# A change to a kernel

A Trainium2 kernel in Tile. Each change is traced through the code before it is run; then its result is given, and at the end why.

## The inputs

From the reference program:

~~~python
D_MODEL = 1024
BATCH = 1
SEQ = 1024
DEPTH = 1
D_FF = 2816
DN_HEADS = 8
DN_DK = 128
DN_DV = 128
CONV_K = 4
CHUNK = 64
SA_HEADS = 8
SA_DH = 128
Q_RANK = 256
KV_RANK = 256
IDX_HEADS = 8
IDX_DIM = 64
TOPK_MAX = 256
Q_BLOCK = 128
REL_BUCKETS = 32
REL_MAX_DIST = 128
EPS = 1e-6
DN_QK_W = DN_HEADS * DN_DK
DN_V_W = DN_HEADS * DN_DV
SA_W = SA_HEADS * SA_DH
IN_SPLITS = (2 * DN_QK_W + DN_V_W,
             DN_V_W,
             DN_HEADS,
             DN_HEADS,
             Q_RANK,
             KV_RANK,
             IDX_DIM,
             IDX_HEADS,
             D_MODEL,
             D_MODEL)
IN_WIDTH = sum(IN_SPLITS)
kernel_name = "hybrid_gdn_dsa_macaron_block"
_first_inputs = setup_inputs
_narrow_inputs = setup_inputs
~~~

The reference program's inputs, by name, type and shape:

~~~text
x: float32 [1, 1024, 1024]
ffn1_norm: float32 [1, 1024]
ffn1_wg: float32 [1, 1024, 2816]
ffn1_wu: float32 [1, 1024, 2816]
ffn1_wd: float32 [1, 2816, 1024]
mix_norm: float32 [1, 1024]
w_in: float32 [1, 1024, 6744]
conv_w: float32 [1, 4, 3072]
a_log: float32 [1, 8]
dt_bias: float32 [1, 8]
dn_out_norm: float32 [1, 128]
q_norm: float32 [1, 256]
kv_norm: float32 [1, 256]
w_uq: float32 [1, 256, 1024]
w_uk: float32 [1, 256, 8, 128]
w_uv: float32 [1, 256, 8, 128]
w_iq: float32 [1, 256, 512]
idx_k_g: float32 [1, 64]
idx_k_b: float32 [1, 64]
rel_bias: float32 [32, 8]
w_o: float32 [1, 1024, 1024]
ffn2_norm: float32 [1, 1024]
ffn2_wg: float32 [1, 1024, 2816]
ffn2_wu: float32 [1, 1024, 2816]
ffn2_wd: float32 [1, 2816, 1024]
final_norm: float32 [1024]
~~~

## The kernel

This version passes the check below. Parts that the changes do not touch are left out, as marked.

~~~python
import math
from contextlib import ExitStack
import concourse.bass as bass
import concourse.tile as tile
from concourse import mybir
from concourse.bass import ds, ts
from concourse.masks import make_identity
from concourse._compat import with_exitstack
F32 = mybir.dt.float32
F32R = mybir.dt.float32r
BF16 = mybir.dt.bfloat16
I32 = mybir.dt.int32
# ... lines 13 to 17 left out
P = 128
D = 1024
S = 1024
NK = D // P
NT = S // P
D_FF = 2816
NF = D_FF // P
H = 8
C = 64
# ... lines 27 to 29 left out
BUCKETS = 32
MAX_DIST = 128
EPS = 1e-6
QSCALE = 128.0 ** -0.5
WSCALE = (8.0 ** -0.5) * (64.0 ** -0.5)
COL_Z = 3072
COL_S = 4096
COL_GA = 4696
COL_GB = 5720
NEAR = 383
BEYOND = -3.2e38
# ... lines 41 to 47 stand in the diff
    def tile(self, shape, dtype, name, tag):
        banks = self.names[tag]
        i = banks[self.turn[tag] % len(banks)]
        self.turn[tag] += 1
        return self.pool.tile(shape, dtype, name=name, tag=f"bank{i}", bufs=1)
class Layer:
    def __init__(self, ctx, tc, I, out, dbg=None):
        self.ctx, self.tc, self.nc, self.I, self.out = ctx, tc, tc.nc, I, out
        self.dbg = dbg or {}
        nc = self.nc
        self.const = self.pool(ctx, "const", 1)
        self.dram = ctx.enter_context(tc.tile_pool(name="dram", bufs=1, space=DRAM))
        self.stat = self.pool(ctx, "stat", 2)
        self.wp = self.pool(ctx, "w", 1)
        self.psum = self.pool(ctx, "psum", 1, space=PSUM)
        self.ident = self.const.tile([P, P], F32, name="ident")
        make_identity(nc, self.ident)
        self.ones = self.const.tile([P, P], F32, name="ones")
        nc.vector.memset(self.ones, 1.0)
    def pool(self, ctx, name, bufs, side="left", **kw):
        return ctx.enter_context(self.tc.tile_pool(name=name, bufs=bufs, side=side, reuse_waits="tile", **kw))
# ... lines 69 to 72 left out
    def rsqrt(self, a, n):
        nc = self.nc
        shape = list(a.shape)
        y = self.stat.tile(shape, F32, name="rs_y", tag=f"rs_y{n}", bufs=2)
        t = self.stat.tile(shape, F32, name="rs_t", tag=f"rs_t{n}", bufs=1)
        nc.vector.tensor_single_scalar(t.bitcast(I32), a.bitcast(I32), 1, ALU.arith_shift_right)
        nc.vector.tensor_scalar(y.bitcast(I32), t.bitcast(I32), -1.0, float(0x5F3759DF), ALU.mult, ALU.add)
        for _ in range(3):
            nc.vector.scalar_tensor_tensor(t, y, -0.5, y, ALU.mult, ALU.mult)
            nc.vector.tensor_mul(t, t, a)
            nc.vector.scalar_tensor_tensor(y, t, 1.5, y, ALU.add, ALU.mult)
        return y
    def split(self, raw, hi, lo, engine="vector"):
        self.nc.scalar.copy(hi, raw)
        if engine == "vector":
            self.nc.vector.tensor_sub(lo, raw, hi)
        else:
            self.nc.gpsimd.tensor_sub(lo, raw, hi)
        return hi, lo
    def slot(self, tag, n=D, dtype=F32):
        t = self.wp.tile([P, D], dtype, name=tag, tag=tag, bufs=2 if tag == "w_raw" else 3)
        return t[:, 0:n] if n < D else t
    def weights(self, srcs, k, f, engine="vector"):
        v = lambda t: t.rearrange("p (k f) -> p k f", k=k)
        raw = v(self.slot("w_raw", k * f))
        c = 0
        for src in srcs:
            n = src.shape[-1]
            self.nc.sync.dma_start(raw[:, :, c:c + n], src)
            c += n
        hi, lo = (v(self.slot(t, k * f, F32R)) for t in ("w_hi", "w_lo"))
        return self.split(raw, hi, lo, engine)
    def mm3(self, ps, wh, wl, rh, rl, first, last):
        mm = self.nc.tensor.matmul
        mm(ps, lhsT=wh, rhs=rh, start=first, stop=False)
        mm(ps, lhsT=wh, rhs=rl, start=False, stop=False)
        mm(ps, lhsT=wl, rhs=rh, start=False, stop=last)
    def show(self, name, ap):
# ... lines 111 to 124 stand in the diff
        nc.vector.tensor_mul(dg, self.ident[:, None, :].to_broadcast([P, 4, P]), r[:, :, None].to_broadcast([P, 4, P]))
# ... lines 126 to 138 stand in the diff
            self.acc = pool.tile([P, 512], F32, name="n_acc", tag="n_acc", bufs=1)
            nc.scalar.activation(self.acc, self.xT[0][h], AF.Square)
            return
# ... lines 142 to 148 stand in the diff
        for t in range(4):
# ... lines 150 to 215 stand in the diff
        self.kvg = self.column(I["kv_norm"][0], 2, "kvg")
        self.dng = self.column(I["dn_out_norm"][0], 1, "dng")
        nc.vector.tensor_scalar_mul(self.dng, self.dng, 0.25)
        self.ikg = cp.tile([P, 1], F32, name="ikg")
        self.ikb = cp.tile([P, 1], F32, name="ikb")
        for t, n in ((self.ikg, "idx_k_g"), (self.ikb, "idx_k_b")):
            for i in range(2):
                nc.sync.dma_start(t[64 * i:64 * i + 64], I[n].rearrange("o d -> d o"))
        cw_rows = cp.tile([96, P], F32, name="cw_rows")
        nc.sync.dma_start(cw_rows, I["conv_w"][0].rearrange("j (c p) -> (j c) p", p=P))
        self.cw = cp.tile([P, 96], F32, name="cw")
        self.alog = cp.tile([P, H], F32, name="alog")
        nc.sync.dma_start(self.alog, I["a_log"].partition_broadcast(P).rearrange("p o h -> p (o h)"))
        self.dtb = cp.tile([P, H], F32, name="dtb")
        nc.sync.dma_start(self.dtb, I["dt_bias"].partition_broadcast(P).rearrange("p o h -> p (o h)"))
        self.eal = cp.tile([P, H], F32, name="eal")
        nc.scalar.activation(self.eal, self.alog, AF.Exp)
        self.same = cp.tile([P, P], F32, name="same")
        nc.gpsimd.memset(self.same, 0.0)
        nc.gpsimd.memset(self.same[0:64, 0:64], 1.0)
        nc.gpsimd.memset(self.same[64:128, 64:128], 1.0)
        self.upto = cp.tile([P, P], F32, name="upto")
        nc.gpsimd.affine_select(out=self.upto, in_=self.same, pattern=[[1, P]], compare_op=ALU.is_ge, fill=0.0, base=0,
                                channel_multiplier=-1)
        self.firsts = cp.tile([P, 2, P], F32, name="firsts")
        nc.gpsimd.memset(self.firsts, 0.0)
        nc.gpsimd.memset(self.firsts[0:64, 0, :], 1.0)
        nc.gpsimd.memset(self.firsts[64:128, 1, :], 1.0)
        self.tri = cp.tile([P, 64], F32, name="tri")
        full = cp.tile([P, P], F32, name="full")
        nc.gpsimd.memset(full, 0.0)
        nc.gpsimd.affine_select(out=full, in_=full, pattern=[[1, P]], compare_op=ALU.is_ge, fill=FAR, base=0, channel_multiplier=-1)
        nc.gpsimd.tensor_copy(self.tri[0:64], full[0:64, 0:64])
        nc.gpsimd.tensor_copy(self.tri[64:128], full[64:128, 64:128])
        self.cw_rows = cw_rows
    def mix_consts_pe(self, ps, tag):
        nc = self.nc
        pt = ps.tile([P, 512], F32, name="cw_ps", tag=tag)
        nc.tensor.transpose(pt[:, 0:96], self.cw_rows, self.ident[0:96, 0:96])
        nc.vector.tensor_copy(self.cw, pt[:, 0:96])
    def near_bias(self, pool, ps, tag):
        nc, I = self.nc, self.I
        rb = self.const.tile([BUCKETS, H], F32, name="rb")
        far = self.const.tile([BUCKETS, H], F32, name="far")
        nc.sync.dma_start(rb, I["rel_bias"])
        nc.sync.dma_start(far, I["rel_bias"][BUCKETS - 1].partition_broadcast(BUCKETS))
        nc.vector.tensor_sub(rb, rb, far)
        oh = pool.tile([BUCKETS, 384], F32, name="oh", tag="n_t", bufs=2)
        nc.sync.dma_start(oh, I["bucket_of"])
        pf = ps.tile([P, 512], F32, name="pf", tag=tag)
        nc.tensor.matmul(pf[0:H, 0:384], lhsT=rb, rhs=oh, start=True, stop=True)
        fs = pool.tile([H, 384], F32, name="fs", tag="n_t", bufs=2)
        nc.vector.tensor_copy(fs, pf[0:H, 0:384])
        row = self.dram.tile([H, 384], F32, name="nb_row")
        nc.sync.dma_start(row, fs)
        wide = self.dram.tile([H, P * 384], F32, name="nb_wide")
        for h in range(H):
            nc.sync.dma_start(wide[h].rearrange("(p f) -> p f", f=384), row[h].partition_broadcast(P))
        self.near_wide = wide
# ... lines 275 to 279 left out
    def small_proj(self, keep, idx, tmp, dec, ps, fill):
# ... lines 281 to 287 left out
        raw = [[(tmp, idx)[c // 2].tile([P, 512], F32, name=f"sp_r{c}{h}", tag=f"sp_r{c}{h}") for h in range(2)] for c in range(4)]
# ... lines 289 to 291 left out
        for h in range(2):
            f = tmp.tile([88, 512], F32, name="sp_l", tag="sp_l", bufs=2)
            nc.scalar.copy(f, rest[h][0:88])
            pt = ps.tile([P, 4, P], F32, name="pt", tag="t")
# ... lines 296 to 303 left out
        for c in range(4):
            pp = self.gemm(ps, self.columns((COL_S + 16 + c * P,)), ("ug", "gu")[c % 2])
# ... lines 306 to 316 left out
        B = [P, 4, 64]
# ... lines 318 to 330 left out
        pst = ps.tile([P, 512], F32, name="sp_ps", tag="t")
# ... lines 332 to 340 left out
        for grp in range(2):
            for h in range(2):
                prb = self.spread(r3[:, 8 * grp + 4 * h:8 * grp + 4 * h + 4], tmp, ps, "t")
# ... lines 344 to 352 left out
            if grp == 0:
                for h in range(2):
# ... lines 355 to 358 left out
                    pt = ps.tile([P, 512], F32, name="pt", tag="t")
# ... lines 360 to 369 left out
    def index_queries(self, tmp, ps, cqr, fill):
        nc = self.nc
        wh, wl = self.weights([self.I["w_iq"][0].rearrange("(k p) f -> p k f", p=P)], 2, 512)
# ... lines 373 to 388 left out
    def scores(self, b, pool, tmp, ps, qs):
        nc = self.nc
        W = (b + 1) * P
        sc = pool.tile([P, W], F32, name=f"sc{b}", tag=f"sc{b}")
        for hd in range(NB_IDX):
            for n0 in range(0, W, 512):
                n = min(512, W - n0)
                pd = ps.tile([P, 512], F32, name="pd", tag="d")
# ... lines 397 to 417 left out
    def pick(self, sc, p):
# ... lines 419 to 423 left out
        def t(name, dtype=F32, w=n):
            return p.tile([P, w], dtype, name="pk_" + name)
        m, cand, flip, keep, inc = t("m", I32), t("cand", I32), t("flip", I32), t("keep", I32), t("inc", I32)
        thr, cnt, need, d, pos, side = t("thr", I32), t("cnt"), t("need"), t("d"), t("pos"), t("side")
# ... lines 428 to 460 left out
        for j, b in enumerate(cols):
            if b in signs:
                junk = p.tile([P, S], F32, name="pk_ja", tag="pk_ja", bufs=1)
                nc.vector.tensor_scalar(junk[:, 0:(b + 1) * P], sc[b], thr[:, j:j + 1].bitcast(F32), 0.0, ALU.is_gt, ALU.add,
                                        accum_out=cnt[:, j:j + 1])
# ... lines 466 to 470 left out
        left = t("left")
# ... lines 472 to 485 left out
    def decays(self, keep, tmp, ps):
# ... lines 487 to 516 left out
        pg = ps.tile([P, 512], F32, name="pg", tag="t")
# ... lines 518 to 533 left out
        pt = ps.tile([P, 512], F32, name="pt", tag="t")
# ... lines 535 to 555 left out
    def gemm(self, ps, weights, tags):
        wh, wl = weights
# ... lines 558 to 585 left out
    def kq_head(self, hd, p, ps, picks):
# ... lines 587 to 597 left out
                pt = ps.tile([P, 512], F32, name="pt", tag="t")
# ... lines 599 to 624 left out
        B = [P, NT, 64]
# ... lines 626 to 631 left out
        for h in range(2):
            pg = ps.tile([P, 4, P], F32, name="pgram", tag="t")
# ... lines 634 to 651 left out
    def v_head(self, hd, p, ps):
# ... lines 653 to 656 left out
        for h in range(2):
            pt = ps.tile([P, 4, P], F32, name="pt", tag="t")
# ... lines 659 to 663 left out
    def solve_blocks(self, k, tmp, ps):
        nc = self.nc
        hs = slice(4 * k, 4 * k + 4)
        br = tmp.tile([P, NT, 4], F32, name="sb_br", tag="sb_br")
        nc.vector.scalar_tensor_tensor(br.rearrange("p t h -> p h t"), self.beta[:, hs], -1.0, self.rk[:, hs], ALU.mult, ALU.mult)
        pt = ps.tile([P, 512], F32, name="pt", tag="t")
# ... lines 670 to 705 left out
    def solve_join(self, k, tmp, ps):
# ... lines 707 to 713 left out
        for g in range(2):
# ... lines 715 to 720 left out
            W = tmp.tile([P, 16, 32], F32, name="sv_w", tag="sv_w", bufs=2)
# ... lines 722 to 780 left out
    def delta(self, p, ps):
        nc = self.nc
        old = None
        for t in range(NT):
# ... lines 785 to 796 left out
            ms = self.stat.tile([P, H], F32, name="o_ms")
# ... lines 798 to 809 left out
            for g in range(2):
                pt = ps.tile([P, 4, P], F32, name="pot", tag="gu"[g])
# ... lines 812 to 816 left out
    def delta_step(self, t, c, old, kq, kd, vb, at, X, o, p, ps):
# ... lines 818 to 820 left out
        first = t == 0 and c == 0
        last = t == NT - 1 and c == 1
# ... lines 823 to 864 left out
    def attn_weights(self, src, n, p, name):
        v = lambda t: t.rearrange("p (k f) -> p k f", k=2)
        raw = v(self.slot("w_raw", 2 * n))
        self.nc.sync.dma_start(raw, src.rearrange("(k p) f -> p k f", p=P))
        return self.split(raw, *(p.tile([P, 2, n], F32R, name=name + t, tag=name + t, bufs=1) for t in ("_hi", "_lo")), "gpsimd")
    def attn_values(self, pair, p, ps):
        nc = self.nc
        wh, wl = self.attn_weights(self.I["w_uv"][0][:, 2 * pair:2 * pair + 2, :].rearrange("r h d -> r (h d)"), 256, p, "wuv")
# ... lines 873 to 883 left out
    def attn_qk(self, hd, p, ps):
# ... lines 885 to 888 left out
        for w, c0, n, scale in ((wq, 0, "aq", QSCALE), (wk, 2, "ak", 1.0)):
            hi, lo = [], []
            for h in range(2):
                pp = ps.tile([P, 512], F32, name="pqk", tag="qk")
# ... lines 893 to 903 left out
    def attn_head(self, hd, p, ps, qk, values, merged, ahead):
        nc = self.nc
        near = self.near_tile(p, hd)
        (qh, ql), (kh, kl) = qk
# ... lines 908 to 911 left out
        for g in range(4):
            probs = []
            for b in (2 * g, 2 * g + 1):
                W = (b + 1) * P
# ... lines 916 to 921 left out
                for n0 in range(0, W, 512):
# ... lines 923 to 926 left out
                    for a0, a1 in ((n0, min(n1, W - n_near)), (max(n0, W - n_near), n1)):
                        if a1 <= a0:
                            continue
                        add = nb[:, a0 - W + 256:a1 - W + 256] if a0 >= W - n_near else self.mask[b][:, a0:a1]
# ... lines 931 to 938 left out
            for j in range(0, 2 * g + 2, 2):
                pt = ps.tile([P, 512], F32, name="pp", tag="pt")
                blocks = [(j, 0), (j, 1), (j + 1, 0), (j + 1, 1)] if j < 2 * g else [(j, 0), (j, 1), (j + 1, 1)]
                n = len(blocks) * P
                for i, (jj, b) in enumerate(blocks):
                    nc.tensor.transpose(pt[:, ts(i, P)], probs[b][:, ts(jj, P)], self.ident)
                ph = p.tile([P, 512], F32R, name="ph", tag="ph", bufs=3)
                pl_ = p.tile([P, 512], F32R, name="plo", tag="plo", bufs=3)
                nc.scalar.copy(ph[:, 0:n], pt[:, 0:n])
                nc.vector.tensor_sub(pl_[:, 0:n], pt[:, 0:n], ph[:, 0:n])
                for i in range(2):
                    a, b = (0, 256) if i == 0 else (256, n)
                    out = po[:, 0:256] if b - a == 256 else po[:, 128:256]
                    self.mm3(out, vh[:, j + i, hv], vl[:, j + i, hv], ph[:, a:b], pl_[:, a:b], j + i == 0, j + i == 2 * g + 1)
            nc.scalar.copy(osa[:, ts(g, 256)], po[:, 0:256])
            if g == 1:
                ahead()
        r = self.stat.tile([P, NT], F32, name="a_r")
# ... lines 957 to 959 left out
        nc.tensor.transpose(pr[0:NT, 0:P], r, self.ident)
        rr = p.tile([NT, P], F32, name="a_rr", tag="a_rr", bufs=2)
        nc.vector.tensor_copy(rr, pr[0:NT, 0:P])
        rd = self.dram.tile([S], F32, name="a_rd", tag="a_rd", bufs=2)
        nc.sync.dma_start(rd.rearrange("(t i) -> t i", i=P), rr)
        for h in range(2):
            od, zg, gb, rb = (p.tile([P, 512], F32, name=n, tag=n, bufs=1) for n in ("od", "zg", "gb", "a_rb"))
            v = ts(h, 512)
            for x, src in ((od, self.odd[hd][:, v]), (zg, self.zgd[hd][:, v]), (gb, self.gbd[hd][:, v]), (rb, rd[v].partition_broadcast(P))):
                nc.sync.dma_start(x, src)
            nc.gpsimd.tensor_mul(od, od, zg)
            nc.vector.tensor_mul(osa[:, v], osa[:, v], rb)
            nc.vector.scalar_tensor_tensor(osa[:, v], gb, 1.0, osa[:, v], ALU.add, ALU.mult)
            nc.gpsimd.tensor_add(merged[:, v], od, osa[:, v])
    def out_proj(self, m, ps, after_tile, after_half):
        nc = self.nc
        w = self.I["w_o"][0].rearrange("(k p) f -> p k f", p=P)
# ... lines 977 to 990 stand in the diff
            x = self.slot(("w_hi", "w_lo", "w_raw")[t // 3])
            for i in range(2):
                pt = ps.tile([P, 512], F32, name="f_pt", tag="m")
                for k in range(4):
                    nc.tensor.transpose(pt[:, ts(k, P)], self.xT[4 * i + k][h][:, ts(t % 4, P)], self.ident)
                nc.scalar.copy(x[:, ts(i, 512)], pt)
            xs.append(x)
        n = len(downs)
# ... lines 999 to 1012 stand in the diff
            nc.vector.tensor_scalar(a, a, 1.0 / D, EPS, ALU.mult, ALU.add)
            r = self.rsqrt(a, 1)
            for i in range(2):
                x = xs[t][:, ts(i, 512)]
                nc.vector.scalar_tensor_tensor(x, x, r, gain[i], ALU.mult, ALU.mult)
                nc.sync.dma_start(self.out[0][ts(t, P), ts(i, 512)], x)
    def run(self):
# ... lines 1020 to 1075 stand in the diff
        with ExitStack() as km:
            keep = self.pool(km, "keep", 1)
            self.masks(keep)
            with ExitStack() as ss:
                ps = Banks(self.psum, g=(0, 1), u=(2, 3), t=(4, 5), d=(6, 7))
                gates = self.gates(self.pool(ss, "gates", 1))
                self.gate_ps, self.splitter = ps, "gpsimd"
                def fill(ahead=0):
                    next(gates, None)
                    while self.gate_cols and len(self.gate_loaded) < ahead:
                        self.gate_weights()
                sp = self.pool(ss, "scores", 1)
                with ExitStack() as c1:
                    idx = self.pool(c1, "idx", 1)
                    with ExitStack() as c2:
                        cqr = self.small_proj(keep, idx, self.pool(c2, "small", 1), self.pool(c2, "dec", 1), ps, fill)
                    fill()
                    tmp = self.pool(c1, "iq", 1)
                    qs = self.index_queries(tmp, ps, cqr, fill)
                    fill()
                    sc = {}
                    for b in range(2, NT):
                        sc[b] = self.scores(b, sp, tmp, ps, qs)
                        if b < 6:
                            fill()
                picker = self.pick(sc, self.pool(ss, "pick", 1))
                def picks(n):
                    for _ in range(n):
                        next(picker, None)
                with ExitStack() as c2:
                    sp = self.pool(c2, "blocks", 1)
                    blocks = [self.solve_blocks(k, sp, ps) for k in range(2)]
                    with ExitStack() as c3:
                        p = self.pool(c3, "qkv", 1)
                        for hd in range(H):
                            self.kq_head(hd, p, ps, picks)
                            for _ in range(9 if hd > 3 else 0):
                                next(blocks[0], None)
                            if 0 < hd < 6:
                                self.v_head(hd - 1, p, ps)
                        for hd in range(5, H):
                            for _ in range(12):
                                with self.tc.high_priority(offset=AHEAD):
                                    next(blocks[1], None)
                            self.v_head(hd, p, ps)
                    self.gate_weights()
                    self.gate_weights()
# ... lines 1123 to 1134 stand in the diff
                self.gate_ps, self.splitter = ps, "vector"
                dpool = self.pool(ss, "delta", 1)
                for i, _ in enumerate(self.delta(dpool, ps)):
                    if i % 2 == 0:
                        fill(2)
                    picks(2)
                for _ in gates:
                    pass
                picks(100)
                hs.close()
                mlp = self.pool(rs, "merged_raw", 1, "right")
                raw = [mlp.tile([P, S], F32, name=f"mr{k}", tag=f"mr{k}") for k in range(NK)]
                ls = ExitStack()
                self.latents(self.pool(ls, "lat", 1, "right"))
            with ExitStack() as c:
                ps = Banks(self.psum, qk=(0,), lg=(2, 4, 5), pt=(6, 7), ao=(1, 3))
                p = self.pool(c, "attn", 1)
                qk = [self.attn_qk(0, p, ps)]
                def ahead():
                    if len(qk) < H:
                        qk.append(self.attn_qk(len(qk), p, ps))
                for i in range(H):
                    if i % 2 == 0:
                        vals = self.attn_values(i // 2, p, ps)
                    self.attn_head(i, p, ps, qk[i], vals, raw[i], ahead)
            ls.close()
        mp = self.pool(ms, "merged", 1)
        hi, lo = ([mp.tile([P, S], F32R, name=f"{n}{k}", tag=f"{n}{k}") for k in range(NK)] for n in ("mh", "ml"))
        for h in range(2):
            for k in range(NK):
                self.split(*(x[k][:, ts(h, 512)] for x in (raw, hi, lo)), "gpsimd" if k % 3 == 1 else "vector")
        rs.close()
        return list(zip(hi, lo)), ms
@with_exitstack
def tile_hybrid_layer(ctx: ExitStack, tc: tile.TileContext, inputs: dict, out: bass.AP):
    Layer(ctx, tc, inputs, out).run()
_INS = ['x', 'ffn1_norm', 'ffn1_wg', 'ffn1_wu', 'ffn1_wd', 'mix_norm', 'w_in', 'conv_w', 'a_log', 'dt_bias', 'dn_out_norm',
        'q_norm', 'kv_norm', 'w_uq', 'w_uk', 'w_uv', 'w_iq', 'idx_k_g', 'idx_k_b', 'rel_bias', 'w_o', 'ffn2_norm', 'ffn2_wg',
        'ffn2_wu', 'ffn2_wd', 'final_norm']
_OUTS = [((1, S, D), 'float32')]
# ... lines 1175 to 1186 left out
def kernel(**inputs):
    import numpy as _np
    import concourse.bacc as _bacc
    import concourse.tile as _tile
    from concourse import mybir as _mybir
    from concourse.bass_utils import run_bass_kernel_spmd as _run
    nc = _bacc.Bacc("TRN2", target_bir_lowering=False, num_devices=1)
    arrays, args = {}, {}
    for name in _INS + ['bucket_of']:
        a = bucket_rows() if name == 'bucket_of' else _np.ascontiguousarray(inputs[name])
        arrays[f"in_{name}_dram"] = a
        args[name] = nc.dram_tensor(f"in_{name}_dram", a.shape, _mybir.dt.from_np(a.dtype), kind="ExternalInput").ap()
    shape, dtype = _OUTS[0]
    out = nc.dram_tensor("out_0_dram", shape, _mybir.dt.from_np(_np.dtype(dtype)), kind="ExternalOutput").ap()
    with _tile.TileContext(nc, schedule_with_timeline_sim=True) as tc:
        tile_hybrid_layer(tc, args, out)
    r = _run(nc, [arrays], core_ids=[0])
    return r.results[0]["out_0_dram"]
~~~

## The check

Each version is built for the chip and then run in the instruction-level simulator with its race detector on. The run must end, and the outputs must be finite and agree with the reference within bounds. A version can fail by a data race, a semaphore race, a deadlock, NaN or inf, wrong values, a read of memory that it has not written, or a refusal by the build. The simulator fills memory that was never written with NaN and refuses most reads of bytes that still belong to an earlier tile. Tile gives a tile its slot at its first write; tiles of one tag take their slots in the order in which the code first writes them, while other ready work may be reordered; a deadlock over slots is found when the kernel is built.

## Change 1, to the kernel above

~~~diff
--- before.py
+++ after.py
@@ -41,7 +41,16 @@
 FAR = -2.0 ** 100
 SIGN_FROM = 4
 AHEAD = 400
-PHASES = ((0, 3), (3, 6), (6, 10), (10, 14), (14, 18), (18, 22))
+PRODUCTS = (
+    (((0, 1, 1), (1, 1, 1)), ((0, 0, 1),), ((1, 0, 1), (1, 1, -1))),
+    (((1, 1, 1),), ((1, 0, 1), (0, 0, -1)), ((0, 0, 1), (1, 0, 1))),
+    (((0, 0, 1),), ((0, 1, 1), (1, 1, -1)), ((0, 1, 1), (1, 1, 1))),
+    (((0, 1, 1), (0, 0, -1)), ((0, 0, 1), (0, 1, 1)), ((1, 1, 1),)),
+    (((0, 0, 1), (1, 1, 1)), ((0, 0, 1), (1, 1, 1)), ((0, 0, 1), (1, 1, 1))),
+    (((0, 0, 1), (1, 0, 1)), ((1, 1, 1),), ((0, 0, -1), (0, 1, 1))),
+    (((1, 0, 1), (1, 1, -1)), ((1, 0, 1), (1, 1, 1)), ((0, 0, 1),)),
+)
+HALF0 = 2
 class Banks:
     def __init__(self, pool, **names):
         self.pool, self.names, self.turn = pool, names, dict.fromkeys(names, 0)
@@ -111,14 +120,26 @@
         if name in self.dbg:
             self.nc.sync.dma_start(self.dbg[name], ap)
     def open_x(self, ctx, side="left"):
-        p = self.pool(ctx, "xT", 1, side)
-        self.xT = [[p.tile([P, 512], F32, name=f"x{k}_{h}", tag=f"x{k}_{h}") for h in range(2)] for k in range(NK)]
-    def open_h(self, ctx, side):
-        self.hp = self.pool(ctx, "hT", 1, side)
+        self.xp = self.pool(ctx, "xT", 1, side)
+    def x_tile(self, k, h, name="x"):
+        return self.xp.tile([P, 512], F32, name=f"{name}{k}_{h}", tag=f"x{k}_{h}")
+    def new_x(self, load=False):
+        self.xT = [[self.x_tile(k, h) for h in range(2)] for k in range(NK)]
+        if load:
+            for k in range(NK):
+                for h in range(2):
+                    self.nc.sync.dma_start(self.xT[k][h], self.xd[h, k])
+    def open_parts(self, ctx, name, j0, j1, side="left"):
+        p = self.pool(ctx, name, 1, side)
+        for j in range(j0, j1):
+            self.parts[j] = p
+    def part(self, j, h, i, dtype=F32R):
+        return self.parts[j].tile([P, 512], dtype, name=f"p{j}_{h}{i}", tag=f"p{j}_{h}{i}")
+    def pair(self, j, h):
+        return self.part(j, h, 0), self.part(j, h, 1)
     def new_h(self):
-        p = self.hp
-        self.hhi = [[p.tile([P, 512], F32R, name=f"hh{k}_{h}", tag=f"hh{k}_{h}") for h in range(2)] for k in range(NK)]
-        self.hlo = [[p.tile([P, 512], F32R, name=f"hl{k}_{h}", tag=f"hl{k}_{h}") for h in range(2)] for k in range(NK)]
+        hl = [[self.pair(k, h) for h in range(2)] for k in range(NK)]
+        self.hhi, self.hlo = ([[hl[k][h][i] for h in range(2)] for k in range(NK)] for i in range(2))
     def spread(self, r, pool, ps, tag):
         nc = self.nc
         dg = pool.tile([P, 4, P], F32, name="n_dg", tag="n_acc", bufs=1)
@@ -126,13 +147,6 @@
         prb = ps.tile([P, 512], F32, name="n_rb", tag=tag)
         nc.tensor.matmul(prb, lhsT=self.ones, rhs=dg.rearrange("p t q -> p (t q)"), start=True, stop=True)
         return prb
-    def scale_half(self, h, gain, r, pool, ps, tag, spent=False):
-        nc = self.nc
-        prb = self.spread(r, pool, ps, tag)
-        for k in range(NK):
-            f = self.xT[k][h] if spent else pool.tile([P, 512], F32, name="n_f", tag="n_t", bufs=2)
-            nc.vector.scalar_tensor_tensor(f, self.xT[k][h], gain[:, k:k + 1], prb, ALU.mult, ALU.mult)
-            self.split(f, self.hhi[k][h], self.hlo[k][h], "gpsimd" if k % 2 else "vector")
     def norm_add(self, h, k, pool):
         nc = self.nc
         if k == 0:
@@ -142,7 +156,7 @@
         sq = pool.tile([P, 512], F32, name="n_sq", tag="n_t", bufs=2)
         nc.scalar.activation(sq, self.xT[k][h], AF.Square)
         nc.gpsimd.tensor_add(self.acc, self.acc, sq)
-    def norm_half(self, h, gain, pool, ps, tag, spent=False):
+    def norm_half(self, h, gain, pool, ps, tag):
         nc = self.nc
         acc = self.acc
         pst = ps.tile([P, 512], F32, name="n_ps", tag=tag)
@@ -150,66 +164,160 @@
             nc.tensor.matmul(pst[:, t:t + 1], lhsT=acc[:, ts(t, P)], rhs=self.ones[:, 0:1], start=True, stop=True)
         a = self.stat.tile([P, 4], F32, name="n_a")
         nc.vector.tensor_scalar(a, pst[:, 0:4], 1.0 / D, EPS, ALU.mult, ALU.add)
-        self.scale_half(h, gain, self.rsqrt(a, 4), pool, ps, tag, spent)
-    def load_half(self, h, gain, pool, npool, ps, tag):
-        nc = self.nc
-        a = self.stat.tile([P, 4], F32, name="l_a")
+        r = self.rsqrt(a, 4)
+        yield
+        prb = self.spread(r, pool, ps, tag)
+        yield
+        for k in range(NK):
+            f = self.xT[k][h]
+            nc.vector.scalar_tensor_tensor(f, f, gain[:, k:k + 1], prb, ALU.mult, ALU.mult)
+        yield
+    def load_half(self, h, gain, npool, ps, tag):
+        nc = self.nc
+        a = self.stat.tile([P, 4, 2], F32, name="l_a")
         xs = []
         for t in range(4):
-            xt = pool.tile([P, D], F32, name="xt", tag=("wd_hi", "wd_lo")[h], bufs=4)
-            nc.sync.dma_start(xt, self.I["x"][0][ts(4 * h + t, P), :])
-            j = npool.tile([P, D], BF16, name="xt_j", tag="n_t", bufs=2)
-            nc.scalar.activation(j, xt, AF.Square, accum_out=a[:, t:t + 1])
-            xs.append(xt)
-        nc.vector.tensor_scalar(a, a, 1.0 / D, EPS, ALU.mult, ALU.add)
-        r = self.rsqrt(a, 4)
+            xs.append([self.part(13 - 2 * h - t // 2, t % 2, i, F32) for i in range(2)])
+            for i in range(2):
+                x = xs[t][i]
+                nc.sync.dma_start(x, self.I["x"][0][ts(4 * h + t, P), ts(i, 512)])
+                j = npool.tile([P, 512], BF16, name="xt_j", tag="b_s", bufs=2)
+                nc.scalar.activation(j, x, AF.Square, accum_out=a[:, t, i:i + 1])
+        yield
+        b = self.stat.tile([P, 4], F32, name="l_b")
+        nc.vector.tensor_add(b, a[:, :, 0], a[:, :, 1])
+        nc.vector.tensor_scalar(b, b, 1.0 / D, EPS, ALU.mult, ALU.add)
+        r = self.rsqrt(b, 4)
+        yield
+        prb = self.spread(r, npool, ps, tag)
+        rb = npool.tile([P, 512], F32, name="l_rb", tag="l_rb", bufs=2)
+        nc.vector.tensor_copy(rb, prb)
+        yield
+        for n, k in enumerate((0, 1, 2, 3, 4, 5, 6, 7) if h == 0 else (0, 4, 1, 5, 2, 6, 3, 7)):
+            pt = ps.tile([P, 512], F32, name="pt", tag="ms"[h == 0])
+            for t in range(4):
+                nc.tensor.transpose(pt[:, ts(t, P)], xs[t][k // 4][:, ts(k % 4, P)], self.ident)
+            f = self.x_tile(k, h, "f")
+            nc.vector.scalar_tensor_tensor(f, pt, gain[:, k:k + 1], rb, ALU.mult, ALU.mult)
+            x = self.part(8 + k // 4, k % 4 // 2, k % 2, F32)
+            nc.scalar.copy(x, pt)
+            nc.sync.dma_start(self.xd[h, k], x)
+            self.xT[k][h] = f
+            if h == 0 and n % 4 == 3:
+                self.mixed((n // 4,), npool)
+            yield
+    def plain(self, h):
         for k in range(NK):
-            pt = ps.tile([P, 512], F32, name="pt", tag=tag)
-            for t in range(4):
-                nc.tensor.transpose(pt[:, ts(t, P)], xs[t][:, ts(k, P)], self.ident)
-            nc.scalar.copy(self.xT[k][h], pt)
-        self.scale_half(h, gain, r, npool, ps, tag)
-    def ffn(self, ap, ps, wg, wu, wd, after_tile=None, after_half=None, first=None, last=None):
-        nc = self.nc
-        wg = wg[0].rearrange("(k p) f -> p k f", p=P)
-        wu = wu[0].rearrange("(k p) f -> p k f", p=P)
-        wd = wd[0]
-        for ph, (f0, f1) in enumerate(PHASES):
-            acts, downs = [], []
-            for f in range(f0, f1):
-                g = self.weights([wg[:, :, ts(f, P)]], NK, P)
-                u = self.weights([wu[:, :, ts(f, P)]], NK, P)
-                if f == 0 and first:
-                    first()
-                raw = self.slot("w_raw")
-                nc.sync.dma_start(raw, wd[ts(f, P), :])
-                downs.append(self.split(raw, *(ap.tile([P, D], F32R, name=t, tag=t, bufs=4) for t in ("wd_hi", "wd_lo"))))
-                a = []
+            self.split(self.xT[k][h], self.hhi[k][h], self.hlo[k][h], "gpsimd" if k % 2 else "vector")
+    def combine(self, terms, scratch, engine):
+        if len(terms) == 1:
+            return terms[0][0]
+        (a, _), (b, sign) = terms
+        t = scratch()
+        (engine.tensor_add if sign > 0 else engine.tensor_sub)(t, a, b)
+        return t
+    def mixed(self, products, pool):
+        nc = self.nc
+        scratch = lambda: pool.tile([P, 512], F32, name="b_m", tag="n_t", bufs=2)
+        for m in products:
+            self.B[m] = []
+            for k in range(4):
+                f = self.combine([(self.xT[4 * kh + k][h], sg) for kh, h, sg in PRODUCTS[m][1]], scratch,
+                                 nc.gpsimd if k % 3 == 1 and m else nc.vector)
+                self.B[m].append(self.split(f, *self.pair(2 * m + k // 2, k % 2), "gpsimd" if k % 3 == 2 and m else "vector"))
+    def two_tiles(self, w, p, mat, C, pool, ps):
+        nc = self.nc
+        raw = []
+        for kh in range(2):
+            t = (self.slot("w_raw") if mat == 0 else pool.tile([P, D], F32, name="w_raw2", tag="w_raw2", bufs=2))
+            t = t.rearrange("p (k f) -> p k f", k=4)
+            nc.sync.dma_start(t, w[:, ts(kh, 4), ts(p, 2 * P)])
+            raw.append(t)
+        scratch = lambda: pool.tile([P, 512], F32, name="b_s", tag="b_s", bufs=2).rearrange("p (k f) -> p k f", k=4)
+        due = []
+        def settle():
+            for pp, sinks in due:
+                for i, h, sg in sinks:
+                    if C[i][h] is None:
+                        C[i][h] = self.x_tile(4 * (p % 2) + 2 * i + h, 1 - mat, "c")
+                        nc.scalar.activation(C[i][h], pp, AF.Copy, scale=float(sg))
+                    else:
+                        (nc.vector.tensor_add if sg > 0 else nc.vector.tensor_sub)(C[i][h], C[i][h], pp)
+            due.clear()
+        for m, (aw, _, sinks) in enumerate(PRODUCTS):
+            a = self.combine([(raw[kh][:, :, ts(i, P)], sg) for kh, i, sg in aw], scratch, nc.gpsimd)
+            wt = self.slot(("w_hi", "w_lo")[m % 2], D, F32R).rearrange("p (i k f) -> p i k f", i=2, k=4)
+            wh, wl = self.split(a, wt[:, 0], wt[:, 1], "gpsimd" if m == 2 else "vector")
+            if p > 0 or m > HALF0:
+                settle()
+            pp = ps.tile([P, 512], F32, name="pst", tag="s")
+            for k in range(4):
+                self.mm3(pp, wh[:, k, :], wl[:, k, :], *self.B[m][k], k == 0, k == 3)
+            due.append((pp, sinks))
+            yield
+        settle()
+    def up(self, wg, wu, pool, ps, second):
+        nc = self.nc
+        wg, wu = (w[0].rearrange("(k p) f -> p k f", p=P) for w in (wg, wu))
+        for p in range(NF // 2):
+            g, u = ([[None] * 2 for _ in range(2)] for _ in range(2))
+            gs, us = (self.two_tiles(w, p, mat, C, pool, ps) for mat, (w, C) in enumerate(((wg, g), (wu, u))))
+            if p == 0:
+                for m in range(HALF0):
+                    next(gs)
+                    next(second, None)
+                    next(us)
+                for _ in second:
+                    pass
+                self.mixed((2,), pool)
+                next(gs)
+                next(us)
+                self.mixed((3,), pool)
+                next(gs)
+                self.mixed((4,), pool)
+                next(us)
+                for m in range(4, 7):
+                    if m > 4:
+                        self.mixed((m,), pool)
+                    next(gs)
+                    next(us)
+            for st in (gs, us):
+                for _ in st:
+                    pass
+            for i in range(2):
                 for h in range(2):
-                    pg = ps.tile([P, 512], F32, name="pg", tag="g")
-                    pu = ps.tile([P, 512], F32, name="pu", tag="u")
-                    for pp, (wh, wl) in ((pg, g), (pu, u)):
-                        for k in range(NK):
-                            self.mm3(pp, wh[:, k, :], wl[:, k, :], self.hhi[k][h], self.hlo[k][h], k == 0, k == NK - 1)
-                    s = ap.tile([P, 512], F32, name="s", tag="s", bufs=1)
-                    nc.scalar.activation(s, pg, AF.Silu)
-                    nc.vector.tensor_mul(s, s, pu)
-                    a.append(self.split(s, *(ap.tile([P, 512], F32R, name=t, tag=t, bufs=8) for t in ("ah", "al")), "gpsimd"))
-                acts.append(a)
+                    nc.scalar.activation(g[i][h], g[i][h], AF.Silu)
+                    nc.vector.tensor_mul(g[i][h], g[i][h], u[i][h])
+                    nc.sync.dma_start(self.actd[2 * p + i][:, ts(h, 512)], g[i][h])
+    def act_parts(self, f0, f1, j0, pool):
+        acts = []
+        for f in range(f0, f1):
+            raw = pool.tile([P, S], F32, name="w_raw2", tag="w_raw2", bufs=2)
+            self.nc.sync.dma_start(raw, self.actd[f])
+            j = (j0 + f - f0) % 14
+            acts.append([self.split(raw[:, ts(h, 512)], *self.pair(j, h), ("gpsimd", "vector")[h]) for h in range(2)])
+        return acts
+    def down(self, wd, phases, pool, ps, after_tile=None, after_half=None):
+        nc = self.nc
+        wd = wd[0].rearrange("(f p) d -> p f d", p=P)
+        acts = self.act_parts(*phases[0], pool)
+        for ph, (f0, f1, _) in enumerate(phases):
             n = f1 - f0
-            if ph == len(PHASES) - 1 and last:
-                last(acts, downs)
-                return
-            for h in range(2):
+            ahead = self.act_parts(*phases[ph + 1], pool) if ph + 1 < len(phases) else None
+            final = ahead is None and after_half
+            for hs in ((0,), (1,)) if final else ((0, 1),):
                 for d in range(NK):
-                    pd = ps.tile([P, 512], F32, name="pd", tag="d")
-                    for i in range(n):
-                        self.mm3(pd, downs[i][0][:, ts(d, P)], downs[i][1][:, ts(d, P)], *acts[i][h], i == 0, i == n - 1)
-                    nc.vector.scalar_tensor_tensor(self.xT[d][h], pd, 0.5, self.xT[d][h], ALU.mult, ALU.add)
-                    if ph == len(PHASES) - 1 and after_tile:
-                        after_tile(h, d)
-                if ph == len(PHASES) - 1 and after_half:
-                    after_half(h)
+                    wh, wl = self.weights([wd[:, f0:f1, ts(d, P)]], n, P)
+                    for h in hs:
+                        pd = ps.tile([P, 512], F32, name="pd", tag="s")
+                        for i in range(n):
+                            self.mm3(pd, wh[:, i, :], wl[:, i, :], *acts[i][h], i == 0, i == n - 1)
+                        nc.vector.scalar_tensor_tensor(self.xT[d][h], pd, 0.5, self.xT[d][h], ALU.mult, ALU.add)
+                        if final:
+                            after_tile(h, d)
+                if final:
+                    after_half(hs[0])
+            acts = ahead
     def mix_consts(self):
         nc, I, cp = self.nc, self.I, self.const
         self.qg = self.column(I["q_norm"][0], 2, "qg")
@@ -977,14 +1085,21 @@
         for h in range(2):
             for d in range(NK):
                 wh, wl = self.weights([w[:, :, ts(d, P)]], NK, P)
-                pd = ps.tile([P, 512], F32, name="pwo", tag="d")
+                pd = ps.tile([P, 512], F32, name="pwo", tag="s")
                 for k in range(NK):
                     self.mm3(pd, wh[:, k, :], wl[:, k, :], m[k][0][:, ts(h, 512)], m[k][1][:, ts(h, 512)], k == 0, k == NK - 1)
                 nc.vector.tensor_add(self.xT[d][h], self.xT[d][h], pd)
                 after_tile(h, d)
             after_half(h)
-    def finish(self, acts, downs, gain, ps):
-        nc = self.nc
+    def finish(self, wd, f0, j0, gain, pool, ps):
+        nc = self.nc
+        acts = self.act_parts(f0, NF, j0, pool)
+        downs = []
+        for i, f in enumerate(range(f0, NF)):
+            raw = self.slot("w_raw")
+            nc.sync.dma_start(raw, wd[0][ts(f, P), :])
+            downs.append([self.split(raw[:, ts(h, 512)], *self.pair(j0 + 4 + i, h), ("gpsimd", "vector")[h]) for h in range(2)])
+        yield
         xs = []
         for t in range(NT):
             h = t // 4
@@ -999,14 +1114,13 @@
         for t in range(NT):
             ss = self.stat.tile([P, 2], F32, name="f_ss")
             for i in range(2):
-                pd = ps.tile([P, 512], F32, name="f_pd", tag="d")
+                pd = ps.tile([P, 512], F32, name="f_pd", tag="s")
                 for j in range(n):
                     ah, al = (a[:, ts(t % 4, P)] for a in acts[j][t // 4])
-                    wh, wl = (w[:, ts(i, 512)] for w in downs[j])
-                    self.mm3(pd, ah, al, wh, wl, j == 0, j == n - 1)
+                    self.mm3(pd, ah, al, *downs[j][i], j == 0, j == n - 1)
                 x = xs[t][:, ts(i, 512)]
                 nc.vector.scalar_tensor_tensor(x, pd, 0.5, x, ALU.mult, ALU.add)
-                jk = self.hp.tile([P, 512], F32, name="f_j", tag=f"hl{i}_0")
+                jk = pool.tile([P, 512], F32, name="f_j", tag="b_s", bufs=2)
                 nc.scalar.activation(jk, x, AF.Square, accum_out=ss[:, i:i + 1])
             a = self.stat.tile([P, 1], F32, name="f_a")
             nc.vector.tensor_add(a, ss[:, 0:1], ss[:, 1:2])
@@ -1020,56 +1134,69 @@
         nc, tc, I = self.nc, self.tc, self.I
         dt = self.dram.tile
         gains = [self.column(I[n][0], NK, n) for n in ("ffn1_norm", "mix_norm", "ffn2_norm")]
-        xd = dt([2, NK, P, 512], F32, name="xd")
+        self.xd = dt([2, NK, P, 512], F32, name="xd")
+        self.actd = dt([NF, P, S], F32, name="actd")
         self.zgd = dt([H, P, S], F32, name="zgd")
         self.gbd = dt([H, P, S], F32, name="gbd")
         self.odd = dt([H, P, S], F32, name="odd")
+        self.parts, self.B = {}, {}
         hs = ExitStack()
-        self.open_h(hs, "right")
-        self.new_h()
-        xs = ExitStack()
-        self.open_x(xs)
+        self.open_parts(hs, "hT", 0, NK, "right")
         with ExitStack() as c:
-            ps = Banks(self.psum, g=(0, 1), u=(2, 3), m=(4, 5), d=(6, 7))
+            ps = Banks(self.psum, s=(0, 1, 2, 3, 4, 5), m=(6, 7))
+            self.open_x(c)
             np_ = self.pool(c, "norm1", 1)
-            ap = self.pool(c, "a1", 1)
-            self.load_half(0, gains[0], ap, np_, ps, "g")
-            def second():
-                self.load_half(1, gains[0], ap, np_, ps, "g")
-                self.mix_consts()
-                self.near_bias(np_, ps, "m")
-                self.mix_consts_pe(ps, "m")
+            self.open_parts(c, "rest1", NK, 14)
+            self.xT = [[None] * 2 for _ in range(NK)]
+            loads = [self.load_half(h, gains[0], np_, ps, "m") for h in range(2)]
+            for _ in range(3):
+                for ld in loads:
+                    next(ld)
+            for _ in loads[0]:
+                pass
+            self.up(I["ffn1_wg"], I["ffn1_wu"], np_, ps, loads[1])
+            self.mix_consts()
+            self.near_bias(np_, ps, "m")
+            self.mix_consts_pe(ps, "m")
+            self.new_x(load=True)
             def to_mix(h):
                 if h == 0:
                     self.new_h()
-                self.norm_half(h, gains[1], np_, ps, "m", spent=True)
+                for _ in self.norm_half(h, gains[1], np_, ps, "m"):
+                    pass
+                self.plain(h)
             def keep_x(h, k):
                 self.norm_add(h, k, np_)
-                nc.sync.dma_start(xd[h, k], self.xT[k][h])
-            self.ffn(ap, ps, I["ffn1_wg"], I["ffn1_wu"], I["ffn1_wd"], after_tile=keep_x, after_half=to_mix, first=second)
-        xs.close()
+                nc.sync.dma_start(self.xd[h, k], self.xT[k][h])
+            self.down(I["ffn1_wd"], ((0, 8, 0), (8, 14, 8), (14, 22, 0)), np_, ps, keep_x, to_mix)
         merged, ms = self.mixer(hs)
         with ExitStack() as c:
-            ps = Banks(self.psum, d=(0, 1), g=(2, 3), u=(4, 5), m=(6, 7))
+            ps = Banks(self.psum, s=(0, 1, 2, 3, 4, 5), m=(6, 7))
             self.open_x(c, "right")
+            self.new_x(load=True)
             np_ = self.pool(c, "norm2", 1, "right")
-            for h in range(2):
-                for k in range(NK):
-                    nc.sync.dma_start(self.xT[k][h], xd[h, k])
-            self.open_h(c, "right")
-            def to_ffn(h):
+            self.open_parts(c, "rest2", 0, 2 * HALF0, "right")
+            def add_x(h, k):
+                self.norm_add(h, k, np_)
+                nc.sync.dma_start(self.xd[h, k], self.xT[k][h])
+            def first(h):
                 if h == 0:
-                    self.new_h()
-                self.norm_half(h, gains[2], np_, ps, "m")
-            self.out_proj(merged, ps, lambda h, k: self.norm_add(h, k, np_), to_ffn)
-            ms.close()
-            ap = self.pool(c, "a2", 1)
-            def last(acts, downs):
-                gain = [self.hp.tile([P, 512], F32, name=f"f_g{i}", tag=f"hh{i}_0") for i in range(2)]
-                for i in range(2):
-                    nc.sync.dma_start(gain[i], I["final_norm"][ts(i, 512)].partition_broadcast(P))
-                self.finish(acts, downs, gain, ps)
-            self.ffn(ap, ps, I["ffn2_wg"], I["ffn2_wu"], I["ffn2_wd"], last=last)
+                    for _ in self.norm_half(0, gains[2], np_, ps, "m"):
+                        pass
+                    self.mixed(range(HALF0), np_)
+            def second():
+                ms.close()
+                self.open_parts(c, "rest3", 2 * HALF0, 14)
+                yield from self.norm_half(1, gains[2], np_, ps, "m")
+            self.out_proj(merged, ps, add_x, first)
+            self.up(I["ffn2_wg"], I["ffn2_wu"], np_, ps, second())
+            self.new_x(load=True)
+            self.down(I["ffn2_wd"], ((0, 6, 0), (6, 12, 6), (12, 18, 12)), np_, ps)
+            gain = [self.part(12, i, 0, F32) for i in range(2)]
+            for i in range(2):
+                nc.sync.dma_start(gain[i], I["final_norm"][ts(i, 512)].partition_broadcast(P))
+            for _ in self.finish(I["ffn2_wd"], 18, 4, gain, np_, ps):
+                pass
     def mixer(self, hs):
         nc = self.nc
         ms, rs = ExitStack(), ExitStack()
@@ -1123,12 +1250,16 @@
                     tmp = self.pool(c2, "join", 1)
                     self.solve_tiles(tmp)
                     join = [self.solve_join(k, tmp, ps) for k in range(2)]
-                    for k in range(2):
-                        with self.tc.high_priority(offset=AHEAD):
-                            for _ in join[k]:
-                                pass
-                    for _ in range(2):
-                        fill(2)
+                    fill(2)
+                    for _ in join[0]:
+                        pass
+                    fill(2)
+                    fill(2)
+                    for _ in join[1]:
+                        pass
+                    fill(2)
+                    fill(2)
+                    fill(2)
                 with self.tc.high_priority(offset=AHEAD):
                     self.delta_state(keep)
                 ps = Banks(self.psum, g=(0,), u=(2,), pq=(4, 5), pv=(1,), pn=(6, 7), po=(3,))
~~~

### Trace

1. The hunks in order.
   - PHASES becomes PRODUCTS (7 products) and HALF0 = 2.
   - open_x and open_h become x_tile (tags `x{k}_{h}`), new_x, and parts (tags `p{j}_{h}{i}`, j 0..13).
   - scale_half goes, norm_half becomes a generator, and load_half is rewritten with parts 8..13 and xd.
   - plain, combine, mixed, two_tiles, up, act_parts and down replace ffn. They use PSUM tag "s", six banks, and SBUF tags w_raw2, b_s and n_t.
   - out_proj moves to tag "s". finish takes its operands from parts.
   - run reorders pools and adds DRAM `actd`. The mixer's join loops lose high_priority and gain fills.

2. Algebra, with A[kh][i] the weights and B[kh][h] the activations.
   - C00 = m1+m4-m5+m6 = A11(B10-B00) + (A00+A11)(B00+B11) - (A00+A10)B11 + (A10-A11)(B10+B11), which leaves A00B00 + A10B10.
   - C10 = m0+m1 = A01B00 + A11B10. C01 = m2+m5 = A00B01 + A10B11.
   - C11 = -m0+m2+m3+m4 leaves A01B01 + A11B11.
   - `combine` ignores the first sign, but every first sign is +1. A first sink with -1 uses `scale=float(sg)`. The table is exact.

3. Shapes in two_tiles. raw is [P,4,256] from `w[:, ts(kh, 4), ts(p, 2 * P)]`. A slice ts(i,P) gives [P,4,128], and wt views 1024 columns as i=2, k=4, f=128. p runs 0..10, so f = 2p+i covers 22. `mm3(pp, ..., *self.B[m][k], ...)` receives a pair. GpSimd touches only SBUF tiles, and PSUM is read only by ScalarE and VectorE.

4. Does a PSUM slot wait on a later settle at p=0? Settling starts only at m>2. The p=0 order is gs0, us0, gs1, us1, gs2, us2: six tiles on six banks. load_half(0) took eight "s" turns before, so gs0 gets bank 2 and gs3 gets bank 2 again. At gs3 the line `settle()` precedes `ps.tile`, freeing gs0, gs1 and gs2. us3 settles its own before taking us0's bank. gs6 needs gs3's bank, settled at gs4. The second half's transposes use "m" (`"ms"[h == 0]` with h=1), so they take none of these. Later p settle once per product. No cycle.

5. Do the C tiles overwrite X tiles still needed? At p=0, gs writes `x0_1..x3_1` (1-mat = 1) at m=3. These held X01, whose last users are mixed(2) and mixed(3), both written before that `next(gs)`. us writes `x0_0..x3_0` at m=3, after mixed(4). X00 has no reader in m5 (B11) or m6 (B10+B11). x4..x7 stay for mixed(5) and (6) and are reused only at p=1. p=2 reuses x0..x3 after the Silu, mul and actd DMA of p=0. Each old tile's readers are written first, so the slots come free.

6. Generator counts. gs receives 2+1+1+3 = 7 nexts, us the same, and the drain runs the last settle. Each B[m] exists before its `next`: m0 and m1 come from load_half(0) at n=3 and n=7, where mixed(1) needs xT[0..7][0], complete at n=7.

7. Parts in FFN1. load_half(0) reads x into j 13 and 12, load_half(1) into 11 and 10, and transposed copies go to j 8 and 9 before the DMA to xd. mixed(m) writes j 2m and 2m+1: m4 takes 8 and 9, m5 takes 10 and 11, m6 takes 12 and 13. All follow `for _ in second`, so the loads' readers are already written. h=1 copies reuse the h=0 tags after those DMAs, in code order.

8. FFN1 down. Phase acts take j 0..7, 8..13, 0..7. At ph=1, `ahead` writes 0..7 after all phase 0 matmuls are written. In the last phase to_mix(0) calls new_h while h=1 acts still sit in `p{k}_1{i}`. Does that clobber them? new_h only names tiles, and plain(0) writes only `p{k}_0{i}`, the h=0 acts, spent by then. plain(1) comes after half 1. The slots turn over by halves.
   Weights: n=8 fills 1024 columns and n=6 takes 768 of w_raw, with view [P,6,128] matching the source.

9. The residual. xd receives raw transposed x, the x tags are then used for C, and new_x(load=True) reads xd back. keep_x sends the updated tile to xd before norm_half scales it in place. The tiles carry those dependencies. n_acc is shared by acc and n_dg: acc's matmuls are written before spread's dg, and the next acc follows it.

10. Space in FFN1, per partition: w 32 KiB, hT 64, xT 32, rest1 48, norm1 = b_s 4 + l_rb 4 + n_acc 2 + n_t 4 + w_raw2 8 = 22. The sum is 198 KiB plus const and stat. The earlier version had 32+64+32+6 plus a1 66 (wd 32, s 2, ah/al 32) = 200 KiB plus the same const. The growth in stat is l_b, tens of bytes, so the total falls by nearly 2 KiB (202,752 against 204,800 bytes before const and stat). The printed const tiles come to about 5 KiB, under the roughly 208 KiB that the Trainium skill's SBUF page gives as usable.

11. FFN2 space. With merged: 32+64+32+18+32 = 178 KiB. After `ms.close()`, rest3 adds 80 and merged leaves: 194 KiB. `second` starts after out_proj is written, so merged has no later reader. mixed(0) and mixed(1) use j 0..3 (rest2) and only h=0 tiles. norm_half(1) reads self.acc from half 1, and no other n_acc tile comes between. mixed(2) needs j 4 and 5, and rest3 is open by the first `next(second, None)`.

12. FFN2 down and finish. Acts take j 0..5, 6..11, then 12, 13, 0..3. after_half is None, so both halves run together. gain reuses `p12_00` and `p12_10` after phase 2's matmuls. finish puts acts in j 4..7 and downs in 8..11, disjoint from 12. xs takes 3 w_hi, 3 w_lo and 2 w_raw slots, matching bufs 3, 3, 2. f 18..21 are added there and 0..17 in down, which covers 22 once each.

13. Mixer. join[0] is still drained before join[1]; only fills are interleaved and priority dropped. Tile orders the accesses. The bodies of gates and solve_join are left out, so whether a gate step keeps a bank across a join cannot be read here. Fills interleaved with other PE work are already in this stage.

14. Can the extra additions spoil accuracy? Every product still uses hi/lo with three matmuls, and sums and differences are formed in fp32 before splitting. Rounding grows slightly, and the downstream top-k could feel that, but nothing printed shows a large loss.

15. Forecast: nothing printed fails. The riskiest access is the C tile written into `x{0..3}_1` while X is being consumed, closed by `self.mixed((3,), pool)` standing before `next(gs)`, with `self.mixed((4,), pool)` before `next(us)` for the other half. Remaining doubt lies in numerical margin and the unseen gate steps.

Verdict before the run: it passes the check (chance of passing: 82 in 100).

### Result

The version passed the check.

## Why change 1 passed

A near version deadlocked:

~~~text
DeadlockException: Deadlock detected!
Tile pt_435 (needed by I-436, InstMatmult from kernel.py::195) is waiting for a slot of tag 'bank3' of pool 'psum' (bufs=1); all of that tag's slots are held by pst_299.
Tile pt_455 (needed by I-456, InstMatmult from kernel.py::195) is waiting for a slot of tag 'bank5' of pool 'psum' (bufs=1); all of that tag's slots are held by pst_337.
Tile w_raw_882 (needed by I-883, InstDMACopy from kernel.py::228) is waiting for a slot of tag 'w_raw' (without tag= or offset=, a tile's tag is its name) of pool 'w' (bufs=2); all of that tag's slots are held by w_raw_274, w_raw_276.
[cut]
~~~

From that version to this one (the hunks that bear on the fault; 7 others are left out):

~~~diff
--- before.py
+++ after.py
@@ -179,17 +182,18 @@
                 x = xs[t][i]
                 nc.sync.dma_start(x, self.I["x"][0][ts(4 * h + t, P), ts(i, 512)])
-                j = npool.tile([P, 512], BF16, name="xt_j", tag=f"n_j{h}", bufs=1)
-                if h:
-                    nc.vector.tensor_tensor_reduce(j, x, x, 1.0, 0.0, ALU.mult, ALU.add, accum_out=a[:, t, i:i + 1])
-                else:
-                    nc.scalar.activation(j, x, AF.Square, accum_out=a[:, t, i:i + 1])
+                j = npool.tile([P, 512], BF16, name="xt_j", tag="b_s", bufs=2)
+                nc.scalar.activation(j, x, AF.Square, accum_out=a[:, t, i:i + 1])
+        yield
         b = self.stat.tile([P, 4], F32, name="l_b")
         nc.vector.tensor_add(b, a[:, :, 0], a[:, :, 1])
         nc.vector.tensor_scalar(b, b, 1.0 / D, EPS, ALU.mult, ALU.add)
-        prb = self.spread(self.rsqrt(b, 4), npool, ps, tag)
-        rb = npool.tile([P, 512], F32, name="l_rb", tag="n_acc", bufs=1)
-        nc.scalar.copy(rb, prb)
-        for k in range(NK):
-            pt = ps.tile([P, 512], F32, name="pt", tag="s")
+        r = self.rsqrt(b, 4)
+        yield
+        prb = self.spread(r, npool, ps, tag)
+        rb = npool.tile([P, 512], F32, name="l_rb", tag="l_rb", bufs=2)
+        nc.vector.tensor_copy(rb, prb)
+        yield
+        for n, k in enumerate((0, 1, 2, 3, 4, 5, 6, 7) if h == 0 else (0, 4, 1, 5, 2, 6, 3, 7)):
+            pt = ps.tile([P, 512], F32, name="pt", tag="ms"[h == 0])
             for t in range(4):
                 nc.tensor.transpose(pt[:, ts(t, P)], xs[t][k // 4][:, ts(k % 4, P)], self.ident)
@@ -230,15 +236,5 @@
         scratch = lambda: pool.tile([P, 512], F32, name="b_s", tag="b_s", bufs=2).rearrange("p (k f) -> p k f", k=4)
         due = []
-        for m, (aw, _, sinks) in enumerate(PRODUCTS):
-            a = self.combine([(raw[kh][:, :, ts(i, P)], sg) for kh, i, sg in aw], scratch, nc.gpsimd)
-            wt = self.slot(("w_hi", "w_lo")[m % 2], D, F32R).rearrange("p (i k f) -> p i k f", i=2, k=4)
-            wh, wl = self.split(a, wt[:, 0], wt[:, 1], "gpsimd" if m == 2 else "vector")
-            pp = ps.tile([P, 512], F32, name="pst", tag="s")
-            for k in range(4):
-                self.mm3(pp, wh[:, k, :], wl[:, k, :], *self.B[m][k], k == 0, k == 3)
-            due.append((pp, sinks))
-            if p == 0 and m < HALF0:
-                yield
-                continue
+        def settle():
             for pp, sinks in due:
                 for i, h, sg in sinks:
@@ -248,6 +244,17 @@
                     else:
                         (nc.vector.tensor_add if sg > 0 else nc.vector.tensor_sub)(C[i][h], C[i][h], pp)
-            due = []
+            due.clear()
+        for m, (aw, _, sinks) in enumerate(PRODUCTS):
+            a = self.combine([(raw[kh][:, :, ts(i, P)], sg) for kh, i, sg in aw], scratch, nc.gpsimd)
+            wt = self.slot(("w_hi", "w_lo")[m % 2], D, F32R).rearrange("p (i k f) -> p i k f", i=2, k=4)
+            wh, wl = self.split(a, wt[:, 0], wt[:, 1], "gpsimd" if m == 2 else "vector")
+            if p > 0 or m > HALF0:
+                settle()
+            pp = ps.tile([P, 512], F32, name="pst", tag="s")
+            for k in range(4):
+                self.mm3(pp, wh[:, k, :], wl[:, k, :], *self.B[m][k], k == 0, k == 3)
+            due.append((pp, sinks))
             yield
+        settle()
     def up(self, wg, wu, pool, ps, second):
         nc = self.nc
@@ -255,14 +262,25 @@
         for p in range(NF // 2):
             g, u = ([[None] * 2 for _ in range(2)] for _ in range(2))
-            steps = [self.two_tiles(w, p, mat, C, pool, ps) for mat, (w, C) in enumerate(((wg, g), (wu, u)))]
+            gs, us = (self.two_tiles(w, p, mat, C, pool, ps) for mat, (w, C) in enumerate(((wg, g), (wu, u))))
             if p == 0:
-                for st in steps:
-                    for _ in range(HALF0):
-                        next(st)
-                second()
-                for _ in range(HALF0, 7):
-                    for st in steps:
-                        next(st)
-            for st in steps:
+                for m in range(HALF0):
+                    next(gs)
+                    next(second, None)
+                    next(us)
+                for _ in second:
+                    pass
+                self.mixed((2,), pool)
+                next(gs)
+                next(us)
+                self.mixed((3,), pool)
+                next(gs)
+                self.mixed((4,), pool)
+                next(us)
+                for m in range(4, 7):
+                    if m > 4:
+                        self.mixed((m,), pool)
+                    next(gs)
+                    next(us)
+            for st in (gs, us):
                 for _ in st:
                     pass
~~~

At p=0 the up projection leaves products unevacuated, so the second half's load could easily have blocked on PSUM.

In the near version, load_half(0) took eight "s" turns. The four early products then took banks 2 and 3 (gate) and 4 and 5 (up). `if p == 0 and m < HALF0: yield; continue` left all four in `due`. `second()` next ran load_half(1), whose `pt` also used tag "s". Those transposes needed banks whose readers stood later in the code. The message shows it: pt_435 waits for bank3, held by pst_299, and pt_455 for bank5, held by pst_337. Banks 2 and 4 must have been in the same position, likely in the cut part. The wait of w_raw_882 is likely downstream: the stalled products never release w_raw_274 and w_raw_276.

Here `tag="ms"[h == 0]` puts half 1's transposes on banks 6 and 7, where each `pt` is evacuated in its own trip. The six products of m=0..2 fill the six "s" banks, and `settle()` stands before `ps.tile` from m=3.

The deciding rule comes from the message and the task's slot rule: first writes of one tag follow code order while other ready work may be reordered, so where a tag has one slot, as these banks do, a holder's last reader must not stand behind the next claimant and wait for it or its results.

The trace in hindsight. The forecast was right. Step 4 decided it: it counts gs0 on bank 2, six tiles on six banks, gs3 back on bank 2 after `settle()`, and the second half's transposes on "m". Steps 5 and 6 add that each C tile and each B[m] comes in the needed order. The recounts hold: 198 KiB against 200, 178 KiB then 194 in FFN2, seven nexts per stream. Step 13 rests on left-out lines of gates and solve_join, and step 14 on a guess about rounding. The pass settles both for the simulator and the test's bounds; a chip run is not run.

To carry over. When a generator delays the evacuation of PSUM tiles, count bank turns in code order across everything written before the evacuation, including transposes of another helper that use the same tag.
